# A change to a kernel

A Trainium2 kernel in raw Bass. Each change is traced through the code before it is run; then its result is given, and at the end why.

## The inputs

From the reference program:

~~~python
D_MODEL = 1024
BATCH = 1
SEQ = 1024
DEPTH = 1
D_MIX = 2 * D_MODEL
D_CONV = D_MIX // 2
D_LRU = D_MIX - D_CONV
CONV_GROUPS = 8
LRU_HEADS = 8
LRU_HEAD_DIM = D_LRU // LRU_HEADS
CONV_KERNEL = 31
SHORT_CONV = 4
LRU_C = 8.0
D_IN = 3 * D_CONV + 2 * D_LRU
EPS = 1e-6
GRID_W = 64
CTX_LEN = 256
N_MIXERS = 2
M_HEADS = 4
M_DV = D_MODEL // M_HEADS
M_DK = M_DV // 2
M_CHUNK = 128
M_PROJ = 2 * M_HEADS * M_DK + 2 * M_HEADS * M_DV + 4 * M_HEADS
F_GROUPS = 8
F_GROUP_DIM = D_MODEL // F_GROUPS
FFN_DIM = 2816
CONV_W = 3
_drawn_inputs = setup_inputs
def setup_inputs(seed=0):
    out = dict(first_inputs(seed))
    for name, value in second_inputs(seed + 1).items():
        if name != "x":
            out[name + "_2"] = value
    return out
def setup_inputs(seed=0):
    import zlib
    import numpy as np
    out = dict(_drawn_inputs(seed))
    spreads = {}
    factors = {'dw_b': 3.961,
     'cln_b': 6.651,
     'pw2_b': 3.675,
     'br': 8.0,
     'bi': 5.924,
     'ffn_conv_b_2': 7.823}
    for name, (base, spread) in spreads.items():
        noise = np.random.default_rng([zlib.crc32(name.encode()), seed]).standard_normal(out[name].shape)
        drawn = base * np.exp(spread * noise) if base else spread * noise
        out[name] = __import__('jax').numpy.asarray(drawn.astype(out[name].dtype))
    for name, factor in factors.items():
        out[name] = (out[name] * factor).astype(out[name].dtype)
    return out
~~~

## The kernel

This version passes the check below. Parts that the changes do not touch are left out, as marked.

~~~python
from contextlib import ExitStack
import concourse.bass as bass
from concourse import mybir
F32 = mybir.dt.float32
F32R = mybir.dt.float32r
ALU = mybir.AluOpType
ACT = mybir.ActivationFunctionType
ds = bass.ds
P = 128
EPS = 1e-6
BIG = 1e30
GRID = 64
def block_pair_kernel(nc, A, out):
    x, ctx = A["x"][0], A["ctx_2"][0]
    SEQ, D = x.shape
    CTX = ctx.shape[0]
    KD = D // P
    NT = SEQ // P
    NC = CTX // P
    TAPS = A["dw_w"].shape[1]
# ... lines 21 to 23 left out
    HEADS, DK, DV = 4, P, D // 4
    ALL = CTX + SEQ
    NCH = ALL // P
    HQ = HEADS * DK
    MP = A["m_in_w_2"].shape[2]
    GATE_ROW = MP - 4 * HEADS
    LRU_C = 8.0
    LOG1P_TERMS = 9
    VW = DV + 1
# ... lines 33 to 42 left out
    proj_d = dram("proj_d", [MP, ALL])
    lf_d = dram("lf_d", [2 * HEADS, ALL])
    rows_d = dram("rows_d", [5 * 2 * HEADS, ALL])
    h_d = dram("h_d", [2, SEQ, D])
    act_d = dram("act_d", [FFN, SEQ])
    stage_rows, col, fill = [], {}, [0]
# ... lines 49 to 51 left out
        col[name] = fill[0]
# ... lines 53 to 73 left out
    with ExitStack() as ctxs:
        def sb(name, shape, dt=F32):
            return ctxs.enter_context(nc.sbuf_tensor(name, shape, dt))
# ... lines 77 to 80 left out
        def share(total, *events):
            at_count = 0
            for name, n in events:
                shared[name] = (total, at_count)
                at_count += n
        share("x_high", ("xh_L1", KD), ("xh_G1", KD), ("xh_G2", KD), ("xh_G3", KD), ("xh_c", KD), ("xh_r", NT), ("xh_G6", KD), ("xh_G7", KF))
        share("x_low", ("xl_L1", KD), ("xl_G1", KD), ("xl_G2", KD), ("xl_G3", KD), ("xl_c", KD), ("xl_Gx", KD), ("xl_r", NT), ("xl_G6", KD), ("xl_G7", KF))
# ... lines 88 to 103 stand in the diff
        XL = sb("XL", [P, KD, SEQ], F32R)
        XCH = sb("XCH", [P, KD, CTX], F32R)
        XCL = sb("XCL", [P, KD, CTX], F32R)
        raw = [sb(f"raw{s}", [P, KD, P]) for s in range(2)]
        wh = [sb(f"wh{s}", [P, KD, P], F32R) for s in range(2)]
        wl = [sb(f"wl{s}", [P, KD, P], F32R) for s in range(2)]
        B1 = sb("B1", [P, KD, SEQ])
        B2 = sb("B2", [P, KD, SEQ])
        VP = SEQ + 32
        LP = SEQ + 4
        SCR = sb("SCR", [P, VP + LP + 5 * SEQ])
# ... lines 115 to 117 left out
        ident = sb("ident", [P, P])
        avg = sb("avg", [P, P])
        mask = [sb(f"mask{d}", [P, P]) for d in range(2)]
        CA = sb("CA", [P, KD, 4])
        MOD = sb("MOD", [P, 3 * KD])
        ADA = sb("ADA", [P, 6 * KD, 2])
        SC = sb("SC", [P, 9, KD])
        eps = sb("eps", [P, 1])
        small = sb("small", [P, 6, 16])
        mprev = sb("mprev", [36, NCH])
        PJc = sb("PJc", [P, NJ])
# ... lines 129 to 135 stand in the diff
        T = [SCR[:, 0:SEQ], SCR[:, VP:VP + SEQ]] + [SCR[:, VP + LP + SEQ * n:VP + LP + SEQ * (n + 1)] for n in range(5)]
        LS = T[0][:, 0:5 * 2 * HEADS * ALL // P].rearrange("p (q w) -> p q w", q=5)
        b2 = B2[:].rearrange("p k t -> p (k t)")
        b1 = B1[:].rearrange("p k t -> p (k t)")
        ls_t, sg_t, vc_t, th_t, cs_t = (b2[:, n * D:(n + 1) * D] for n in range(3, 8))
        ada_t = b2[:, 0:3 * D].rearrange("p (k n) -> p k n", k=KD)
# ... lines 142 to 147 stand in the diff
            return PV[:, col[name]:col[name] + n]
        RF, RI, RB, RM, RZ, RO = (b2[0:36, ALL * n:ALL * (n + 1)] for n in range(6))
# ... lines 150 to 164 stand in the diff
        gates_in = ev("gate_weights_landed")
        class Product:
            unit, tile = 0, 0
# ... lines 168 to 175 left out
        GcG, Gc = Product(1), Product(3 * HQ // P)
        GxG, Gx = Product(1), Product(GATE_ROW // P)
        G5 = Product(KD)
# ... lines 179 to 184 left out
        class Chain:
            def __init__(self, eng, name):
                self.eng, self.sem, self.base, self.i, self.n, self.k = eng, ev(name), 0, 0, 0, 0
            def loop(self, i, n):
                self.base, self.i, self.n, self.k = self.base + self.k, i, n, 0
            def done(self, times):
                assert self.k == self.n, (self.k, self.n)
                self.base, self.i, self.n, self.k = self.base + self.n * times, 0, 0, 0
            def sig(self, ins):
                self.k += 1
                ins.then_inc(self.sem, 1)
            def wait(self, back=0):
                self.eng.wait_ge(self.sem, self.i * self.n + (self.base + self.k - back))
            def link(self, ins):
                self.sig(ins)
# ... lines 200 to 205 stand in the diff
            def unit(U, slot, src, kc=KD, counted=False):
                sp.wait_ge(lo_done, U + 1)
                if counted:
                    sp.sem_inc(ev("sp_passed"), 1)
                sp.dma_start(raw[slot][:, 0:kc, :], src).then_inc(landed[slot], 16)
            def token_load(i, s, src):
# ... lines 212 to 214 left out
                sp.dma_start(T[1 + s], src).then_inc(ev(f"tok_in{s}"), 16)
            for name in BEGIN_AT_ONE:
                sp.sem_inc(ev(name), 1)
            sp.wait_ge(*at("stage_zero", 1))
            for t, r, n, src in stage_rows:
                sp.dma_start(SCR[r:r + n, t * P:(t + 1) * P], src).then_inc(ev("stage_in"), 16)
# ... lines 221 to 236 left out
            def l1_unit(j, pos):
                U = 6 * j + pos
                slot = pos % 2
# ... lines 240 to 322 left out
            W = ALL // 16
# ... lines 324 to 330 left out
            sp.dma_start(RI[0:HEADS, :], proj_d[GATE_ROW:GATE_ROW + HEADS, :]).then_inc(ev("rows_in"), 16)
            sp.dma_start(UN[0][32:32 + HEADS, :], proj_d[GATE_ROW + 2 * HEADS:GATE_ROW + 3 * HEADS, :]).then_inc(ev("rows_in"), 16)
# ... lines 333 to 341 left out
            unit(Gx.U + Gx.n - 1, 1, cols_of(m_in_w, 0, KD, (Gx.n - 1) * P))
            unit(G5.U, 0, cols_of(m_out_w, 0, KD, 0))
            proj_store(Gx.n - 2 + Gc.n + 2, 0, (Gx.n - 2) * P, CTX, ALL)
# ... lines 345 to 389 stand in the diff
            unit(G5.U + KD - 1, 1, cols_of(m_out_w, 0, KD, (KD - 1) * P))
            unit(G6.U, 0, cols_of(up_w, 0, KD, FFN))
            for s in range(2):
                sp.wait_ge(*at(f"x2_out{s}", 16 * KD // 2))
            sp.wait_ge(*at("read_free", NT))
# ... lines 395 to 398 left out
            def act_store(j):
                sp.wait_ge(*at("act_sb", j + 1))
                sp.dma_start(act_d[ds(P * j, P), :], T[2]).then_inc(ev("act_out"), 16)
# ... lines 402 to 429 left out
        def _(pool):
            step = Chain(pool, "pool_step")
            tt = nc.gpsimd.tensor_tensor
# ... lines 433 to 504 left out
            with pool.Fori(0, KD // 2) as i:
                for s in range(2):
# ... lines 507 to 509 left out
                    tt(T[4], T[4], T[3], ALU.add).then_inc(ev("ssq_ok"), 1)
                    tt(T[6], T[6], T[5], ALU.add).then_inc(ev("ssq_ok"), 1)
            low_tiles(GcG)
# ... lines 513 to 530 stand in the diff
            nc.gpsimd.memset(T[5], 0.0).then_inc(ev("xssq_zero"), 1)
            with pool.Fori(0, KD // 2) as i:
                for s in range(2):
# ... lines 534 to 536 left out
                    tt(T[4], T[4], T[3], ALU.add).then_inc(ev("yssq_ok"), 1)
            low_tiles(G6)
            for g in range(len(down)):
                last = g == len(down) - 1
# ... lines 541 to 551 left out
        def _(act):
# ... lines 553 to 691 left out
            with act.Fori(0, KD // 2) as i:
                for s in range(2):
# ... lines 694 to 698 left out
                    f(T[3], x1, ACT.Square).then_inc(ev("sq1"), 1)
                    f(T[5], x1, ACT.Square, scale=pcol("final_g", t)).then_inc(ev("sq_ok"), 1)
# ... lines 701 to 703 left out
            for k in range(KD):
                f(XCH[:, k, :], cn[:, k, :], ACT.Identity, scale=SC[:, 4, k:k + 1], bias=ADA[:, k, 1:2]).then_inc(ev("xh_c"), 1)
            act.wait_ge(*at("stat1_ps2", 1))
# ... lines 707 to 723 stand in the diff
                    one(0, 0, g.U + 3, PS[g.T % 2], taken[g.T % 2], (g.U + 1, 0))
            proj_tiles(GcG, 0, CTX, lambda t: pcol("gate_b"))
            proj_tiles(Gc, 1, CTX, lambda t: pcol("m_in_b", t + HEADS))
            proj_tiles(GxG, 1 + Gc.n, SEQ, lambda t: pcol("gate_b"))
# ... lines 728 to 773 stand in the diff
                    t = 2 * i + s
                    b = (G5.T + s) % 2
                    act.wait_ge(unit_used, 2 * i + (G5.U + s + 3))
                    f(B1[:, ds(t, 1), :].rearrange("p a t -> p (a t)"), PS[b][:], ACT.Copy).then_inc(ev("y_sb"), 1)
                    act.wait_ge(*at("yssq_ok", t + 1))
                    f(T[3], PS[b][:], ACT.Square).then_inc(ev("ysq_ok"), 1)
                    act.wait_ge(*at("y_sb", t + 1))
                    act.wait_ge(*at("ysq_ok", t + 1))
                    act.sem_inc(taken[b], 1)
            act.wait_ge(*at("stat2_ps", 1))
            f(T[6], PS[2][:], ACT.Sqrt, bias=eps[:]).then_inc(ev("n2_sd"), 1)
# ... lines 785 to 838 left out
        def _(pe):
            mm = nc.tensor.matmul
# ... lines 841 to 874 left out
            def token(i, s, both=True):
# ... lines 876 to 883 left out
                for k in range(KD):
                    last = nc.tensor.transpose(PS[2 + s][:, k * P:(k + 1) * P], T[3 + s][:, k * P:(k + 1) * P], ident[:])
# ... lines 886 to 894 left out
            for q in range(6):
                pe.wait_ge(*at(f"mod_in{q % 2}", 16 * (q // 2 + 1)))
                w = B2[:, 4 * (q % 2):4 * (q % 2) + 4, :].rearrange("p a (b n) -> p (a b) n", n=4 * P)
                for c in range(4):
                    for k in range(KD):
                        last = mm(PS[3][:, 8 * q + 2 * c:8 * q + 2 * c + 2], w[:, k, c * P:(c + 1) * P], CA[:, k, 0:2],
                                  start=(k == 0), stop=(k == KD - 1))
                last.then_inc(ev("mod_used"), 1)
            def ada(j, half):
                pe.wait_ge(*at("ada_in", 32 * j + 16 * (half + 1)))
                for c in range(3):
                    for k in range(KD):
                        last = mm(PS[3][:, 512 * half + 2 * c:512 * half + 2 * c + 2], ada_t[:, k, c * P:(c + 1) * P], CA[:, k, 2:4],
# ... lines 908 to 910 left out
            with pe.Fori(0, KD) as j:
# ... lines 912 to 918 left out
                for c, ps in enumerate((PS[2], PS[3])):
                    for n, (W, Y) in enumerate(((wh[0], xsH), (wl[0], xsH), (wh[0], xsL))):
                        for h in range(0, SEQ, 512):
                            last = mm(ps[:, h:h + 512], W[:, c, :], Y[:, h:h + 512], start=(n == 0), stop=(n == 2))
# ... lines 923 to 942 left out
            pe.wait_ge(*at("ada_sb", KD))
# ... lines 944 to 951 left out
            pe.wait_ge(*at("xl_c", KD))
            for g in (GcG, Gc):
                tiles(g, X=(XCH, XCL), n=CTX)
# ... lines 955 to 1011 stand in the diff
            stat(PS[2], T[4], "stat2_ps")
            pe.wait_ge(*at("xssq_ok", KD))
            stat(PS[3], T[5], "stat3_ps")
# ... lines 1015 to 1022 left out
            for t in range(NT):
                if t >= 2:
                    pe.wait_ge(*at("fin_sb", t - 1))
                for k in range(KD):
                    last = nc.tensor.transpose(PS[t % 2][:, k * P:(k + 1) * P], B1[:, k, t * P:(t + 1) * P], ident[:])
                last.then_inc(ev("out_ps"), 1)
        @block.vector
        def _(dve):
# ... lines 1031 to 1191 left out
            def g3(t, s, i, ps, tk):
                row = B2[:, ds(t, 1), :].rearrange("p a t -> p (a t)")
# ... lines 1194 to 1251 left out
            for q in range(5):
                reverse(UN[q], RQ[q])
            dve.sem_inc(ev("rows_sb"), 1)
# ... lines 1255 to 1325 stand in the diff
            for k in range(KD):
                dve.wait_ge(*at("y_sb", KD))
                step.link(V.tensor_tensor(B1[:, k, :], B1[:, k, :], T[6], ALU.mult))
                dve.wait_ge(*at(f"x2_in{k % 2}", 16 * (k // 2 + 1)))
                stt(out=B2[:, k, :], in0=B1[:, k, :], scalar=SC[:, 6, k:k + 1], in1=T[k % 2], op0=ALU.mult, op1=ALU.add).then_inc(ev("x3_sb"), 1)
# ... lines 1331 to 1333 left out
            dve.sem_inc(ev("n2_done"), 1)
# ... lines 1335 to 1367 left out
            for g, (k0, kc) in enumerate(down):
# ... lines 1369 to 1372 left out
                def down_evac(t, s, i, ps, tk, g=g):
                    row = B1[:, ds(t, 1), :].rearrange("p a t -> p (a t)")
                    ins = V.tensor_copy(row, ps[:]) if g == 0 else V.tensor_tensor(row, ps[:], row, ALU.add)
# ... lines 1376 to 1404 left out
~~~

## The check

Each version is built for the chip and then run in the instruction-level simulator with its race detector on. The run must end, and the outputs must be finite and agree with the reference within bounds. A version can fail by a data race, a semaphore race, a deadlock, NaN or inf, wrong values, a read of memory that it has not written, or a refusal by the build. The simulator fills memory that was never written with NaN and refuses most reads of bytes that still belong to an earlier tile.

## Change 1, to the kernel above

~~~diff
--- before.py
+++ after.py
@@ -88,16 +88,20 @@
         share("dve_stage", *((n, 1) for n in ("stage_zero", "pv", "pj", "mod_ok", "sc_ok", "var_ok", "n1_ms", "x1_used", "lf_sb", "rows_sb", "rec_zero", "n2_done")))
         share("pe_stage", *((n, 1) for n in ("stage_ps", "mean_ps", "var_ps", "stat1_ps", "stat1_ps2", "stat2_ps", "stat3_ps", "stat4_ps")))
         share("act_stage", *((n, 1) for n in ("lam_e", "ln_sd", "n1_sd1", "n1_sd2", "f_e", "n2_sd", "n3_sd", "n4_sd")))
+        for a, b, n in (("xsh", "w_ok", KD), ("xsl", "va_ok", KD), ("i_ok", "kw_ok", KD), ("r_ok", "t_ps", KD), ("th_ok", "e_ok", KD),
+                        ("m2", "q2_ok", KD), ("mult_ok", "d_ok", KD), ("lx_sb", "s_ps", KD), ("ls_sb", "den_ps", KD), ("a_ok", "num_ps", KD),
+                        ("rms0", "gate_ok", NT // 2 + 1), ("rms1", "hs_ok", NT // 2 + 1)):
+            share(f"{a}_then_{b}", (a, n), (b, 0))
         share("pool_stage", ("msum_zero", 1), ("pads_zero", 2), ("xssq_zero", 1))
         def ev(name):
             name = shared.get(name, (name, 0))[0]
             if name not in sems:
                 sems[name] = sem(name)
             return sems[name]
-        BEGIN_AT_ONE = ("ada_used", "cs_free0", "cs_free1", "res_free0", "res_free1", "read_free", "msum_ok", "num_ps", "xs_ok",
+        BEGIN_AT_ONE = ("ada_used", "cs_free0", "cs_free1", "res_free0", "res_free1", "read_free", "msum_ok", "xs_ok",
                         "ri_ps", "lru_out", "lru_y", "vpad_ok", "cs_out", "proj_out0", "proj_out1", "h_out0", "h_out1",
                         "ffn_conv", "ffn_silu", "act_sb", "xT_sb0", "xT_sb1", "xnT_sb0", "xnT_sb1", "xnT_pe0", "xnT_pe1",
-                        "xT_out0", "xT_out1", "cs_sb", "ada_sb", "p_ok", "num_free", "yT_ok", "act_out", "bx")
+                        "xT_out0", "xT_out1", "cs_sb", "ada_sb", "p_ok", "num_free", "yT_free0", "yT_free1", "act_out", "bx", "h_sb0", "h_sb1")
         def at(name, n):
             return ev(name), n + (1 if name in BEGIN_AT_ONE else shared.get(name, (name, 0))[1])
         XH = sb("XH", [P, KD, SEQ], F32R)
@@ -129,7 +133,7 @@
         PJd = sb("PJd", [P, NJ])
         PJa = sb("PJa", [P, NJ])
         lam4 = sb("lam4", [P, 4, KD])
-        cols = [sb(f"cols{d}", [P, 24]) for d in range(2)]
+        rec_t = [sb(f"rec{d}", [P, HEADS]) for d in range(2)]
         PS = [ctxs.enter_context(nc.psum_tensor(f"PS{b}", [P, SEQ], F32)) for b in range(4)]
         vpad = SCR[:, 0:VP]
         lxpad = SCR[:, VP:VP + LP]
@@ -142,6 +146,7 @@
         xsH = XCH[:].rearrange("p k t -> p (k t)")[:, 0:SEQ]
         xsL = XCL[:].rearrange("p k t -> p (k t)")[:, 0:SEQ]
         xs_t, r_t, i_t, a_t, msum_t = T[2:7]
+        HN = T[4:6]
         def pcol(name, k=0):
             return PV[:, ds(k + col[name], 1)]
         def pvec(name, n):
@@ -150,15 +155,33 @@
         UN = [b1[0:36, 2 * D + ALL * n:2 * D + ALL * (n + 1)] for n in range(4)] + [RB]
         RQ = [RI, RF, RO, RZ, RM]
         M = []
-        for flat in (b1, b2):
-            off, m = 0, {}
-            for name, n, k in (("q", HQ, HEADS), ("k", HQ, HEADS), ("v", D, D // P), ("M", HQ, HEADS), ("U", HQ, HEADS),
-                               ("kw", HQ, HEADS), ("va", HEADS * VW, HEADS), ("q2", HQ, HEADS), ("p", HQ, HEADS),
-                               ("h", D, HEADS), ("C", HEADS * VW, HEADS)):
-                m[name] = flat[:, off:off + n].rearrange("p (k n) -> p k n", k=k)
-                off += n
-            m["rows"] = flat[0:3 * HEADS, off:off + P]
+        for d, flat in enumerate((b1, b2)):
+            m = {}
+            def take(buf, off, *parts):
+                for name, n, k in parts:
+                    m[name] = buf[:, off:off + n].rearrange("p (k n) -> p k n", k=k)
+                    off += n
+                return off
+            loaded = [("q", HQ, HEADS), ("k", HQ, HEADS), ("v", D, D // P), ("U", HQ, HEADS), ("M", HQ, HEADS)]
+            n_loaded = sum(n for _, n, _ in loaded)
+            m["slots"] = []
+            for slot, (buf, off) in enumerate(((flat, 0), (SCR, d * n_loaded))):
+                end = take(buf, off, *loaded)
+                m["slots"].append({name: m[name] for name, _, _ in loaded} | {
+                    "qkv": buf[:, off:off + 2 * HQ + D].rearrange("p (k n) -> p k n", n=P),
+                    "kv": buf[:, off + HQ:off + 2 * HQ + D].rearrange("p (k n) -> p k n", n=P),
+                    "UM": buf[:, off + 2 * HQ + D:end].rearrange("p (k n) -> p k n", n=P)})
+            end = take(flat, n_loaded, ("kw", HQ, HEADS), ("va", HEADS * VW, HEADS), ("q2", HQ, HEADS), ("p", HQ, HEADS),
+                       ("h", D, HEADS), ("C", HEADS * VW, HEADS))
             M.append(m)
+        NCOL = 3 * 2 * HEADS
+        COLS = b1[:, end:end + NCH * NCOL].rearrange("p (c n) -> p c n", n=NCOL)
+        ECOL = b2[:, end:end + NCH * 4 * HEADS].rearrange("p (c n) -> p c n", n=4 * HEADS)
+        ROWS = b2[0:NCOL, n_loaded + HQ:n_loaded + HQ + ALL]
+        def chunk_of(n, d):
+            if isinstance(n, int):
+                return n if d == 0 else (NC - 1 - n if n < NC else NC + NCH - 1 - n)
+            return n if d == 0 else n * -1 + (NC + NCH - 1)
         landed = [sem("landed0"), sem("landed1")]
         hi_done, lo_done, unit_used = sem("hi_done"), sem("lo_done"), sem("unit_used")
         taken = [sem("psum_taken0"), sem("psum_taken1")]
@@ -200,6 +223,28 @@
                 self.wait()
         def bc(a, n):
             return a.rearrange("p (h o) -> p h o", o=1).to_broadcast([a.shape[0], a.shape[1], n])
+        def recurrence(eng, prepare, heads, step=None, steps=0):
+            def pair(k, at4, seq, seq_next, more=True):
+                nxt = at4 + 1
+                if more:
+                    prepare(k + nxt // 4, nxt % 4 // 2, nxt % 2, seq_next)
+                heads(k, at4 // 2, at4 % 2, seq)
+            assert NC == 2 and NT % 2 == 0
+            prepare(0, 0, 0, False)
+            for u in range(4):
+                pair(0, u, False, u == 3)
+            with eng.Fori(0, NT // 2 - 1) as i:
+                if step:
+                    step.loop(i, steps)
+                for u in range(4):
+                    pair(i + 1, u, True, True)
+            if step:
+                step.done(NT // 2 - 1)
+            for u in range(4):
+                pair(NCH // 2 - 1, u, True, True, u < 3)
+        def indices(k, slot, d):
+            n, x = 2 * k + slot, 4 * k + (2 * slot + d)
+            return n, x, n + -NC, x + -2 * NC
         block = ctxs.enter_context(nc.Block())
         @block.sync
         def _(sp):
@@ -345,45 +390,55 @@
             proj_store(Gx.n - 1 + Gc.n + 2, 1, (Gx.n - 1) * P, CTX, ALL)
             sp.wait_ge(*at("rows_sb", 1))
             for q, (f, b) in enumerate(zip(RQ, UN)):
-                sp.dma_start(rows_d[q * 2 * HEADS:q * 2 * HEADS + HEADS, :], f[0:HEADS, :]).then_inc(ev("rows_out"), 16)
-                sp.dma_start(rows_d[q * 2 * HEADS + HEADS:(q + 1) * 2 * HEADS, :], b[32:32 + HEADS, :]).then_inc(ev("rows_out"), 16)
+                for d, r in enumerate((f[0:HEADS, :], b[32:32 + HEADS, :])):
+                    row = (2 * q + d) * HEADS if q < 3 else NCOL + (2 * d + q - 3) * HEADS
+                    sp.dma_start(rows_d[row:row + HEADS, :], r).then_inc(ev("rows_out"), 16)
             sp.wait_ge(*at("rows_out", 16 * 10))
             for s in range(2):
                 sp.wait_ge(*at(f"proj_out{s}", 16 * (1 + (Gc.n + Gx.n) // 2)))
-            def chunk_load(n, d, c, first=False, outputs=True):
-                m = M[d]
-                if not first:
-                    sp.wait_ge(*at(f"chunk_free{d}", n))
-                def load(dst, src, name="chunk_in"):
-                    sp.dma_start(dst, src).then_inc(ev(f"{name}{d}"), 16)
-                for dst, r0, k in ((m["k"], HQ, HEADS), (m["v"], 2 * HQ, D // P)):
-                    load(dst, proj_d[r0:r0 + k * P, :].rearrange("(h p) t -> p h t", p=P)[:, :, ds(c, P)])
-                for q in range(3):
-                    r = q * 2 * HEADS + d * HEADS
-                    load(m["rows"][q * HEADS:(q + 1) * HEADS, :], rows_d[r:r + HEADS, ds(c, P)])
-                for q, dst in ((3, m["U"]), (4, m["M"])):
-                    r = q * 2 * HEADS + d * HEADS
-                    load(dst, rows_d[r:r + HEADS, ds(c, P)].rearrange("(o h) t -> o h t", o=1).to_broadcast([P, HEADS, P]))
-                if outputs:
-                    load(m["q"], proj_d[0:HQ, :].rearrange("(h p) t -> p h t", p=P)[:, :, ds(c, P)], "q_in")
-            for j in range(NC):
-                chunk_load(j, 0, j * P, j == 0, False)
-                chunk_load(j, 1, (NC - 1 - j) * P, j == 0, False)
-            with sp.Fori(0, NT) as j:
-                chunk_load(j + NC, 0, j * P + CTX)
-                chunk_load(j + NC, 1, j * (-P) + (ALL - P))
+            sp.dma_start(ROWS, rows_d[0:NCOL, :]).then_inc(ev("gate_rows_in"), 16)
+            def chunk_load(n, d, slot, outputs=True):
+                m = M[d]["slots"][slot]
+                if not isinstance(n, int) or n >= 2:
+                    sp.wait_ge(*at(f"chunk_free{d}", n + -1))
+                c = chunk_of(n, d) * P
+                r0 = 0 if outputs else HQ
+                sp.dma_start(m["qkv" if outputs else "kv"],
+                             proj_d[r0:2 * HQ + D, :].rearrange("(h p) t -> p h t", p=P)[:, :, ds(c, P)]).then_inc(ev(f"chunk_in{d}{slot}"), 16)
+                r = NCOL + 2 * HEADS * d
+                sp.dma_start(m["UM"], rows_d[r:r + 2 * HEADS, ds(c, P)].rearrange("(o h) t -> o h t", o=1)
+                             .to_broadcast([P, 2 * HEADS, P])).then_inc(ev(f"chunk_in{d}{slot}"), 16)
+            def h_store(j, d):
+                sp.wait_ge(*at(f"h_sb{d}", j + 1))
+                sp.dma_start(h_d[d][ds((chunk_of(j + NC, d) + -NC) * P, P), :], M[d]["h"].rearrange("p h e -> p (h e)")).then_inc(ev(f"h_out{d}"), 16)
+            for n in range(4):
                 for d in range(2):
-                    sp.wait_ge(*at(f"h_sb{d}", j + 1))
-                    t = j * P if d == 0 else j * (-P) + (SEQ - P)
-                    sp.dma_start(h_d[d][ds(t, P), :], M[d]["h"].rearrange("p h e -> p (h e)")).then_inc(ev(f"h_out{d}"), 16)
+                    chunk_load(n, d, n % 2, n >= NC)
+            with sp.Fori(0, NT // 2 - 1) as i:
+                for u in range(2):
+                    for d in range(2):
+                        h_store(2 * i + u, d)
+                        chunk_load(2 * i + (u + NC + 2), d, u)
+            for j in range(NT - 2, NT):
+                for d in range(2):
+                    h_store(j, d)
+            def read_load(c, s, free=None):
+                o = T[s].rearrange("p (k t) -> p k t", k=KD)
+                if free is not None:
+                    sp.wait_ge(*at("hs_ok", free))
+                for d, B in enumerate((B1, B2)):
+                    sp.dma_start(B[:, ds(c, 1), :], h_d[d].rearrange("(c p) e -> p c e", p=P)[:, ds(c, 1), :]).then_inc(ev(f"h_in{s}"), 16)
+                if free is not None:
+                    sp.wait_ge(*at("read_free", free))
+                sp.dma_start(o, proj_d[GATE_ROW - D:GATE_ROW, :].rearrange("(k p) t -> p k t", p=P)[:, :, ds(P * c + CTX, P)]).then_inc(ev(f"o_in{s}"), 16)
             for d in range(2):
                 sp.wait_ge(*at(f"h_out{d}", 16 * NT))
-            with sp.Fori(0, NT) as c:
-                sp.wait_ge(*at("read_free", c))
-                sp.dma_start(T[0], h_d[0][ds(P * c, P), :]).then_inc(ev("read_in"), 16)
-                sp.dma_start(T[1], h_d[1][ds(P * c, P), :]).then_inc(ev("read_in"), 16)
-                sp.dma_start(T[2].rearrange("p (k t) -> p k t", k=KD),
-                             proj_d[GATE_ROW - D:GATE_ROW, :].rearrange("(k p) t -> p k t", p=P)[:, :, ds(P * c + CTX, P)]).then_inc(ev("read_in"), 16)
+                sp.wait_ge(*at(f"chunk_free{d}", NCH))
+            for s in range(2):
+                read_load(s, s)
+            with sp.Fori(0, NT // 2 - 1) as i:
+                for s in range(2):
+                    read_load(2 * i + s + 2, s, 2 * i + s + 1)
             with sp.Fori(0, (KD - 2) // 2) as i:
                 for s in range(2):
                     unit(G5.U + 1 + 2 * i + s, 1 - s, cols_of(m_out_w, 0, KD, 2 * P * i + (1 + s) * P))
@@ -513,18 +568,20 @@
             low_tiles(Gc)
             low_tiles(GxG)
             low_tiles(Gx)
-            def q2(j, d):
-                pool.wait_ge(*at(f"q_in{d}", 16 * (j + 1)))
-                pool.wait_ge(*at("w_ok", 2 * NC + 2 * j + d + 1))
-                pool.wait_ge(*at("num_ps", HEADS * (2 * j + d)))
-                tt(M[d]["q2"], M[d]["q"], M[d]["U"], ALU.mult).then_inc(ev("q2_ok"), 1)
-            with pool.Fori(0, NT) as j:
-                for d in range(2):
-                    q2(j, d)
-            with pool.Fori(0, NT) as c:
-                pool.wait_ge(*at("so_ok", c + 1))
-                o = T[2].rearrange("p (k t) -> p k t", k=KD)
-                tt(o, o, bc(pvec("m_norm_g_2", KD), P), ALU.mult).then_inc(ev("gate_ok"), 1)
+            def q2(j, d, slot):
+                m = M[d]["slots"][slot]
+                pool.wait_ge(*at("w_ok", 2 * j + (2 * NC + d + 1)))
+                pool.wait_ge(*at("dc_ps", HEADS * 2 * j + HEADS * (2 * NC + d - 1)))
+                tt(M[d]["q2"], m["q"], m["U"], ALU.mult).then_inc(ev("q2_ok"), 1)
+            with pool.Fori(0, NT // 2) as i:
+                for u in range(2):
+                    for d in range(2):
+                        q2(2 * i + u, d, u)
+            with pool.Fori(0, NT // 2) as i:
+                for s in range(2):
+                    pool.wait_ge(*at(f"o_in{s}", 16 * i + 16))
+                    o = T[s].rearrange("p (k t) -> p k t", k=KD)
+                    tt(o, o, bc(pvec("m_norm_g_2", KD), P), ALU.mult).then_inc(ev("gate_ok"), 1)
             pool.wait_ge(*at("read_free", NT))
             pool.wait_ge(*at("xl_r", NT))
             nc.gpsimd.memset(T[4], 0.0).then_inc(ev("yssq_ok"), 1)
@@ -707,17 +764,18 @@
             f(T[3], PS[2][:], ACT.Sqrt, bias=eps[:]).then_inc(ev("n1_sd1"), 1)
             act.wait_ge(*at("n1_ms", 1))
             f(T[3], T[1], ACT.Sqrt, bias=eps[:]).then_inc(ev("n1_sd2"), 1)
-            def proj_tiles(g, n0, width, bias):
+            def proj_tiles(g, n0, width, bias, first=0, end=None, fn=ACT.Identity):
                 def one(t, par, u_wait, ps, tk, hi_args):
                     s = (n0 + par) % 2
                     high_at(*hi_args)
                     act.wait_ge(unit_used, u_wait)
                     act.wait_ge(*at(f"proj_out{s}", 8 * t + 8 * (n0 - s)))
-                    f(B1[:, s, 0:width], ps[:, 0:width], ACT.Identity, bias=bias(t)).then_inc(ev("proj_sb"), 1)
+                    f(B1[:, s, 0:width], ps[:, 0:width], fn, bias=bias(t)).then_inc(ev("proj_sb"), 1)
                     act.wait_ge(*at("proj_sb", t + (n0 + 1)))
                     act.sem_inc(tk, 1)
+                end = end or g.n
                 if g.n >= 2:
-                    with act.Fori(0, g.n // 2) as i:
+                    with act.Fori(first // 2, end // 2) as i:
                         for s in range(2):
                             one(2 * i + s, s, 2 * i + (g.U + s + 3), PS[(g.T + s) % 2], taken[(g.T + s) % 2], (g.U + 1 + s, i))
                 else:
@@ -728,46 +786,54 @@
             act.wait_ge(*at("f_in", 32))
             step.link(f(LS[:, 1, :], LS[:, 0, :], ACT.Abs))
             f(LS[:, 1, :], LS[:, 1, :], ACT.Exp, scale=-1.0).then_inc(ev("f_e"), 1)
-            proj_tiles(Gx, 2 + Gc.n, SEQ, lambda t: pcol("m_in_b", t))
-            def chunk(q, n, d, j=None):
-                m = M[d]
-                act.wait_ge(*at(f"chunk_in{d}", 112 * n + 112))
+            proj_tiles(Gx, 2 + Gc.n, SEQ, lambda t: pcol("m_in_b", t), 0, Gx.n - KD)
+            proj_tiles(Gx, 2 + Gc.n, SEQ, lambda t: pcol("m_in_b", t), Gx.n - KD, Gx.n, ACT.Sigmoid)
+            act.wait_ge(*at("cols_sb", 1))
+            f(ECOL, COLS[:, :, 2 * HEADS:NCOL], ACT.Exp).then_inc(ev("ecol"), 1)
+            def weights(k, slot, d, seq):
+                m = M[d]["slots"][slot]
+                n, x, j, y = indices(k, slot, d)
+                act.wait_ge(*at(f"chunk_in{d}{slot}", 32 * k + 32))
                 f(m["U"], m["U"], ACT.Exp).then_inc(ev("w_ok"), 1)
-                act.wait_ge(*at("t_ps", q + 1))
+                if seq:
+                    act.wait_ge(*at("d_ok", y + 1))
+                    f(m["M"], m["M"], ACT.Exp, scale=-1.0).then_inc(ev("e_ok"), 1)
+                act.wait_ge(*at("t_ps", x + 1))
                 act.wait_ge(*at("rec_zero", 1))
-                f(m["va"][:, :, 0:DV], PS[1][:].rearrange("p (h e) -> p h e", h=HEADS), ACT.Copy).then_inc(ev("va_ok"), 1)
-                act.wait_ge(*at("cols_sb", q + 1))
-                f(cols[d][:, 12:20], cols[d][:, 4:12], ACT.Exp).then_inc(ev("eg_ok"), 1)
-                if j is not None:
-                    x = 2 * j + d
-                    act.wait_ge(*at("d_ok", x + 1))
-                    f(m["M"], m["M"], ACT.Exp, scale=-1.0).then_inc(ev("e_ok"), 1)
-                    for h in range(HEADS):
-                        act.wait_ge(*at("rec_ok", HEADS * x + h + 1))
-                        if h == 0:
-                            act.wait_ge(*at(f"h_out{d}", 16 * j))
-                        bank = (PS[2][:, 512:512 + DV], PS[3][:, 0:DV])[h % 2]
-                        f(m["h"][:, h, :], bank, ACT.Copy, scale=cols[d][:, 20 + h:21 + h]).then_inc(ev("num_free"), 1)
-                    act.wait_ge(*at("num_free", HEADS * x + HEADS))
-                    act.sem_inc(ev(f"h_sb{d}"), 1)
-            for n in range(NC):
-                for d in range(2):
-                    chunk(2 * n + d, n, d)
-            with act.Fori(0, NT) as j:
-                for d in range(2):
-                    chunk(2 * j + (2 * NC + d), j + NC, d, j)
-            with act.Fori(0, NT) as c:
-                step.loop(c, 1)
-                act.wait_ge(*at("read_in", 48 * c + 48))
-                f(T[2], T[2], ACT.Sigmoid).then_inc(ev("so_ok"), 1)
+                f(M[d]["va"][:, :, 0:DV], PS[1][:].rearrange("p (h e) -> p h e", h=HEADS), ACT.Copy).then_inc(ev("va_ok"), 1)
+            def heads(k, slot, d, seq):
+                if not seq:
+                    return
+                n, x, j, y = indices(k, slot, d)
+                act.wait_ge(*at("rec_ok", y + 1))
+                act.wait_ge(*at(f"h_out{d}", 16 * j))
+                for h in range(HEADS):
+                    act.wait_ge(*at("num_ps", HEADS * y + (h // 2 * 2 + 2)))
+                    f(M[d]["h"][:, h, :], PS[3][:, DV * h:DV * (h + 1)], ACT.Copy, scale=rec_t[d][:, h:h + 1]).then_inc(ev("num_free"), 1)
+                act.wait_ge(*at("num_free", HEADS * y + HEADS))
+                act.sem_inc(ev(f"h_sb{d}"), 1)
+            recurrence(act, weights, heads)
+            def read_ssq(c):
                 act.wait_ge(*at("hs_ok", c + 1))
                 for h in range(HEADS):
-                    ins = f(T[3][:, h * DV:(h + 1) * DV], T[0][:, h * DV:(h + 1) * DV], ACT.Square, accum_out=small[:, 3, h:h + 1])
+                    e = slice(h * DV, (h + 1) * DV)
+                    ins = f(B2[:, ds(c, 1), e].rearrange("p a e -> p (a e)"), B1[:, ds(c, 1), e].rearrange("p a e -> p (a e)"), ACT.Square,
+                            accum_out=small[:, 3, h:h + 1])
                 step.link(ins)
                 f(small[:, 4, 0:HEADS], small[:, 3, 0:HEADS], ACT.Sqrt, scale=1.0 / DV, bias=eps[:]).then_inc(ev("hrms"), 1)
+            def read_high(c, s):
                 act.wait_ge(*at("yT_ok", c + 1))
-                f(XH[:, :, ds(P * c, P)], T[5].rearrange("p (k t) -> p k t", k=KD), ACT.Copy).then_inc(ev("xh_r"), 1)
-            step.done(NT)
+                f(XH[:, :, ds(P * c, P)], T[2 + s].rearrange("p (k t) -> p k t", k=KD), ACT.Copy).then_inc(ev("xh_r"), 1)
+            read_ssq(0)
+            read_ssq(1)
+            with act.Fori(0, NT // 2 - 1) as i:
+                step.loop(i, 2)
+                for s in range(2):
+                    read_ssq(2 * i + s + 2)
+                    read_high(2 * i + s, s)
+            step.done(NT // 2 - 1)
+            read_high(NT - 2, 0)
+            read_high(NT - 1, 1)
             with act.Fori(0, KD // 2) as i:
                 for s in range(2):
                     high_at(G5.U + 1 + s, i)
@@ -955,57 +1021,71 @@
             pe.wait_ge(*at("xl_Gx", KD))
             tiles(GxG)
             tiles(Gx)
-            NUM = [PS[2][:, 512:512 + VW], PS[3][:, 0:VW]]
-            DC = [PS[3][:, 512:512 + VW], PS[0][:, 512:512 + VW]]
-            def chunk(q, n, d, j=None):
-                m = M[d]
-                pe.wait_ge(*at(f"chunk_in{d}", 112 * n + 112))
-                pe.wait_ge(*at("kw_ok", q))
-                pe.wait_ge(*at("va_ok", q))
-                pe.wait_ge(*at("c_ok", HEADS * q))
+            DC = [PS[2][:, 512:512 + VW], PS[0][:, 512:512 + VW]]
+            DEN = PS[0][:, SEQ - HEADS:SEQ]
+            pe.wait_ge(taken[0], (G5.T + 1) // 2 + 1)
+            pe.wait_ge(taken[1], G5.T // 2 + 1)
+            pe.wait_ge(*at("gate_rows_in", 16))
+            for c in range(NCH):
+                last = nc.tensor.transpose(PS[1][:, NCOL * c:NCOL * (c + 1)], ROWS[:, P * c:P * (c + 1)], ident[0:NCOL, 0:NCOL])
+            last.then_inc(ev("cols_ps"), 1)
+            def transposes(k, slot, d, seq):
+                m = M[d]["slots"][slot]
+                n, x, j, y = indices(k, slot, d)
+                pe.wait_ge(*at(f"chunk_in{d}{slot}", 32 * k + 32))
+                if isinstance(x, int) and x == 0:
+                    pe.wait_ge(*at("cols_sb", 1))
+                pe.wait_ge(*at("kw_ok", x))
                 for h in range(HEADS):
                     nc.tensor.transpose(PS[0][:, h * P:(h + 1) * P], m["k"][:, h, :], ident[:])
+                pe.wait_ge(*at("va_ok", x))
                 for h in range(D // P):
-                    nc.tensor.transpose(PS[1][:, h * P:(h + 1) * P], m["v"][:, h, :], ident[:])
-                nc.tensor.transpose(PS[0][:, 512:512 + 3 * HEADS], m["rows"], ident[0:3 * HEADS, 0:3 * HEADS]).then_inc(ev("t_ps"), 1)
-                if j is not None:
-                    x = 2 * j + d
-                    pe.wait_ge(*at(f"q_in{d}", 16 * j + 16))
-                    pe.wait_ge(*at("p_ok", x))
+                    last = nc.tensor.transpose(PS[1][:, h * P:(h + 1) * P], m["v"][:, h, :], ident[:])
+                last.then_inc(ev("t_ps"), 1)
+                if seq:
+                    if not (isinstance(y, int) and y == 0):
+                        pe.wait_ge(*at("p_ok", y))
                     for h in range(HEADS):
                         last = mm(PS[2][:, h * P:(h + 1) * P], m["k"][:, h, :], m["q"][:, h, :], start=True, stop=True)
                     last.then_inc(ev("s_ps"), 1)
-                    pe.wait_ge(*at("p_ok", x + 1))
-                    pe.wait_ge(*at("q2_ok", x + 1))
-                pe.wait_ge(*at("va_ok", q + 1))
-                pe.wait_ge(*at("kw_ok", q + 1))
+            def heads(k, slot, d, seq):
+                m = M[d]
+                n, x, j, y = indices(k, slot, d)
+                pe.wait_ge(*at("va_ok", x + 1))
+                pe.wait_ge(*at("kw_ok", x + 1))
+                if seq:
+                    pe.wait_ge(*at("p_ok", y + 1))
+                    pe.wait_ge(*at("q2_ok", y + 1))
+                    pe.wait_ge(*at("c_ok", HEADS * x))
+                    for h in range(HEADS):
+                        mm(DEN[:, h:h + 1], m["p"][:, h, :], m["va"][:, h, DV:VW], start=True, stop=False)
+                        last = mm(DEN[:, h:h + 1], m["q2"][:, h, :], m["C"][:, h, DV:VW], start=False, stop=True)
+                    last.then_inc(ev("den_ps"), 1)
+                    pe.wait_ge(*at("num_free", HEADS * y))
                 for h in range(HEADS):
-                    if j is not None:
-                        if h >= 2:
-                            pe.wait_ge(*at("num_free", HEADS * x + h - 1))
-                        else:
-                            pe.wait_ge(*at("num_free", HEADS * x))
-                        mm(NUM[h % 2], m["p"][:, h, :], m["va"][:, h, :], start=True, stop=False)
-                        mm(NUM[h % 2], m["q2"][:, h, :], m["C"][:, h, :], start=False, stop=True).then_inc(ev("num_ps"), 1)
+                    if seq:
+                        num = PS[3][:, DV * h:DV * (h + 1)]
+                        mm(num, m["p"][:, h, :], m["va"][:, h, 0:DV], start=True, stop=False)
+                        mm(num, m["q2"][:, h, :], m["C"][:, h, 0:DV], start=False, stop=True).then_inc(ev("num_ps"), 1)
                     if h >= 2:
-                        pe.wait_ge(*at("c_ok", HEADS * q + h - 1))
+                        pe.wait_ge(*at("c_ok", HEADS * x + (h - 1)))
+                    elif not seq:
+                        pe.wait_ge(*at("c_ok", HEADS * x))
+                    elif h == 1:
+                        pe.wait_ge(*at("rec_ok", y + 1))
                     mm(DC[h % 2], m["kw"][:, h, :], m["va"][:, h, :], start=True, stop=True).then_inc(ev("dc_ps"), 1)
-            pe.wait_ge(taken[0], (G5.T + 1) // 2 + 1)
-            pe.wait_ge(taken[1], G5.T // 2 + 1)
-            pe.wait_ge(*at("rec_zero", 1))
-            for n in range(NC):
-                for d in range(2):
-                    chunk(2 * n + d, n, d)
-            with pe.Fori(0, NT) as j:
-                for d in range(2):
-                    chunk(2 * j + (2 * NC + d), j + NC, d, j)
+            recurrence(pe, transposes, heads)
             pe.wait_ge(*at("c_ok", HEADS * 2 * NCH))
-            with pe.Fori(0, NT) as c:
-                pe.wait_ge(*at("hn_ok", c + 1))
-                pe.wait_ge(*at("yT_ok", c))
-                for k in range(KD):
-                    last = nc.tensor.transpose(PS[0][:, k * P:(k + 1) * P], T[4][:, k * P:(k + 1) * P], ident[:])
-                last.then_inc(ev("hT_ps"), 1)
+            pe.wait_ge(*at("kw_ok", 2 * NCH))
+            with pe.Fori(0, NT // 2) as i:
+                for s in range(2):
+                    c = 2 * i + s
+                    pe.wait_ge(*at("hn_ok", c + 1))
+                    pe.wait_ge(*at(f"yT_free{s}", i))
+                    for k in range(KD):
+                        last = nc.tensor.transpose(PS[s][:, k * P:(k + 1) * P],
+                                                   HN[s][:, k * P:(k + 1) * P], ident[:])
+                    last.then_inc(ev("hT_ps"), 1)
             pe.wait_ge(*at("xl_r", NT))
             tiles(G5)
             pe.wait_ge(*at("yssq_ok", KD + 1))
@@ -1255,71 +1335,87 @@
             dve.wait_ge(*at("rows_out", 16 * 10))
             for s in range(2):
                 dve.wait_ge(*at(f"proj_out{s}", 16 * (1 + (Gc.n + Gx.n) // 2)))
+            dve.wait_ge(*at("cols_ps", 1))
+            V.tensor_copy(COLS, PS[1][:, 0:NCH * NCOL].rearrange("p (c n) -> p c n", n=NCOL)).then_inc(ev("cols_sb"), 1)
             for d in range(2):
                 step.link(V.memset(M[d]["C"], 0.0))
                 step.link(V.memset(M[d]["va"][:, :, DV:VW], 1.0))
             dve.sem_inc(ev("rec_zero"), 1)
-            NUM = [PS[2][:, 512:512 + VW], PS[3][:, 0:VW]]
-            DC = [PS[3][:, 512:512 + VW], PS[0][:, 512:512 + VW]]
-            def chunk(q, n, d, j=None):
-                m = M[d]
-                a, en, eg, rec = cols[d][:, 0:4], cols[d][:, 12:16], cols[d][:, 16:20], cols[d][:, 20:24]
-                dve.wait_ge(*at("t_ps", q + 1))
-                V.tensor_copy(cols[d][:, 0:12], PS[0][:, 512:512 + 3 * HEADS]).then_inc(ev("cols_sb"), 1)
-                if j is not None:
-                    x = 2 * j + d
-                    dve.wait_ge(*at(f"chunk_in{d}", 112 * n + 112))
-                    dve.wait_ge(*at("cols_sb", q + 1))
-                    step.link(V.tensor_tensor(m["M"], m["M"], bc(a, P), ALU.subtract))
+            dve.wait_ge(*at("cols_sb", 1))
+            dve.wait_ge(*at("ecol", 1))
+            step.link(V.tensor_scalar(ECOL[:, :, 0:2 * HEADS], ECOL[:, :, 0:2 * HEADS], float(DK) ** 0.5, None, ALU.mult))
+            DC = [PS[2][:, 512:512 + VW], PS[0][:, 512:512 + VW]]
+            DEN = PS[0][:, SEQ - HEADS:SEQ]
+            def col(cols, q, n, d):
+                return cols[:, ds(chunk_of(n, d), 1), (2 * q + d) * HEADS:(2 * q + d + 1) * HEADS].rearrange("p a h -> p (a h)")
+            def weigh(k, slot, d, seq):
+                m, w = M[d]["slots"][slot], M[d]
+                n, x, j, y = indices(k, slot, d)
+                if seq:
+                    dve.wait_ge(*at(f"chunk_in{d}{slot}", 32 * k + 32))
+                    step.link(V.tensor_tensor(m["M"], m["M"], bc(col(COLS, 0, n, d), P), ALU.subtract))
                     stt(out=m["M"], in0=m["M"], scalar=0.0, in1=mask[d][:].rearrange("p (o t) -> p o t", o=1).to_broadcast([P, HEADS, P]), op0=ALU.max, op1=ALU.add).then_inc(ev("d_ok"), 1)
-                dve.wait_ge(*at("eg_ok", q + 1))
-                V.tensor_tensor(m["kw"], PS[0][:, 0:HQ].rearrange("p (h n) -> p h n", h=HEADS), bc(eg, P), ALU.mult).then_inc(ev("kw_ok"), 1)
-                if j is not None:
-                    step.link(V.tensor_scalar(en, en, float(DK) ** 0.5, None, ALU.mult))
-                    dve.wait_ge(*at("s_ps", x + 1))
-                    dve.wait_ge(*at("e_ok", x + 1))
-                    V.tensor_tensor(m["p"], PS[2][:, 0:HQ].rearrange("p (h n) -> p h n", h=HEADS), m["M"], ALU.mult).then_inc(ev("p_ok"), 1)
+                dve.wait_ge(*at("t_ps", x + 1))
+                V.tensor_tensor(w["kw"], PS[0][:, 0:HQ].rearrange("p (h n) -> p h n", h=HEADS), bc(col(ECOL, 1, n, d), P), ALU.mult).then_inc(ev("kw_ok"), 1)
+                if seq:
+                    dve.wait_ge(*at("s_ps", y + 1))
+                    dve.wait_ge(*at("e_ok", y + 1))
+                    V.tensor_tensor(w["p"], PS[2][:, 0:HQ].rearrange("p (h n) -> p h n", h=HEADS), m["M"], ALU.mult).then_inc(ev("p_ok"), 1)
+            def heads(k, slot, d, seq):
+                n, x, j, y = indices(k, slot, d)
+                if seq:
+                    dve.wait_ge(*at("den_ps", y + 1))
+                    dve.wait_ge(*at(f"h_sb{d}", j))
+                    r = rec_t[d][:]
+                    step.link(stt(out=r, in0=DEN, scalar=-1.0, in1=col(ECOL, 0, n, d), op0=ALU.mult, op1=ALU.max))
+                    step.link(V.tensor_tensor(r, DEN, r, ALU.max))
+                    V.reciprocal(r, r).then_inc(ev("rec_ok"), 1)
                 last = P - 1 if d == 0 else 0
-                dve.wait_ge(*at("w_ok", q + 1))
+                dve.wait_ge(*at("w_ok", x + 1))
                 for h in range(HEADS):
-                    if j is not None:
-                        dve.wait_ge(*at("num_ps", HEADS * x + h + 1))
-                        den, r = NUM[h % 2][:, DV:VW], rec[:, h:h + 1]
-                        step.link(V.tensor_scalar(r, den, -1.0, en[:, h:h + 1], ALU.mult, ALU.max))
-                        step.link(V.tensor_tensor(r, den, r, ALU.max))
-                        V.reciprocal(rec[:, h:h + 1], rec[:, h:h + 1]).then_inc(ev("rec_ok"), 1)
-                    dve.wait_ge(*at("dc_ps", HEADS * q + h + 1))
-                    dve.wait_ge(*at("c_ok", HEADS * q + h))
-                    stt(out=m["C"][:, h, :], in0=m["C"][:, h, :], scalar=m["U"][:, h, last:last + 1], in1=DC[h % 2],
+                    dve.wait_ge(*at("dc_ps", HEADS * x + (h + 1)))
+                    C = M[d]["C"][:, h, :]
+                    stt(out=C, in0=C, scalar=M[d]["slots"][slot]["U"][:, h, last:last + 1], in1=DC[h % 2],
                         op0=ALU.mult, op1=ALU.add).then_inc(ev("c_ok"), 1)
-                dve.wait_ge(*at("c_ok", HEADS * q + HEADS))
+                dve.wait_ge(*at("c_ok", HEADS * x + HEADS))
                 dve.sem_inc(ev(f"chunk_free{d}"), 1)
-            for n in range(NC):
-                for d in range(2):
-                    chunk(2 * n + d, n, d)
-            with dve.Fori(0, NT) as j:
-                step.loop(j, 2 * (2 + 2 * HEADS))
-                for d in range(2):
-                    chunk(2 * j + (2 * NC + d), j + NC, d, j)
-            step.done(NT)
-            with dve.Fori(0, NT) as c:
-                step.loop(c, 2)
-                dve.wait_ge(*at("read_in", 48 * c + 48))
-                V.tensor_tensor(T[0], T[0], T[1], ALU.add).then_inc(ev("hs_ok"), 1)
+            recurrence(dve, weigh, heads, step, 4 * 3)
+            def read_sum(c, s, i):
+                dve.wait_ge(*at(f"h_in{s}", 32 * i + 32))
+                row = B1[:, ds(c, 1), :]
+                V.tensor_tensor(row, row, B2[:, ds(c, 1), :], ALU.add).then_inc(ev("hs_ok"), 1)
+            def read_norm(c, s, i):
                 dve.wait_ge(*at("hrms", c + 1))
                 step.link(V.reciprocal(small[:, 5, 0:HEADS], small[:, 4, 0:HEADS]))
                 dve.wait_ge(*at("hs_ok", c + 1))
-                V.tensor_tensor(T[4].rearrange("p (h e) -> p h e", h=HEADS), T[0].rearrange("p (h e) -> p h e", h=HEADS),
+                if not isinstance(c, int) or c >= 2:
+                    dve.wait_ge(*at("hT_ps", c + -1))
+                V.tensor_tensor(HN[s].rearrange("p (h e) -> p h e", h=HEADS), B1[:, ds(c, 1), :].rearrange("p a (h e) -> p (a h) e", h=HEADS),
                                 bc(small[:, 5, 0:HEADS], DV), ALU.mult).then_inc(ev("hn_ok"), 1)
+            def read_gate(c, s):
                 dve.wait_ge(*at("hT_ps", c + 1))
                 dve.wait_ge(*at("gate_ok", c + 1))
-                V.tensor_tensor(T[5], PS[0][:], T[2], ALU.mult).then_inc(ev("yT_ok"), 1)
+                V.tensor_tensor(T[2 + s], PS[s][:], T[s], ALU.mult).then_inc(ev("yT_ok"), 1)
+                dve.wait_ge(*at("yT_ok", c + 1))
+                dve.sem_inc(ev(f"yT_free{s}"), 1)
+                dve.sem_inc(ev("read_free"), 1)
                 dve.wait_ge(*at("xh_r", c + 1))
-                step.link(V.tensor_tensor(XL[:, :, ds(P * c, P)], T[5].rearrange("p (k t) -> p k t", k=KD),
-                                          XH[:, :, ds(P * c, P)].bitcast(F32), ALU.subtract))
-                dve.sem_inc(ev("xl_r"), 1)
-                dve.sem_inc(ev("read_free"), 1)
-            step.done(NT)
+                V.tensor_tensor(XL[:, :, ds(P * c, P)], T[2 + s].rearrange("p (k t) -> p k t", k=KD),
+                                XH[:, :, ds(P * c, P)].bitcast(F32), ALU.subtract).then_inc(ev("xl_r"), 1)
+                dve.wait_ge(*at("xl_r", c + 1))
+            read_sum(0, 0, 0)
+            read_norm(0, 0, 0)
+            read_sum(1, 1, 0)
+            read_norm(1, 1, 0)
+            with dve.Fori(0, NT // 2 - 1) as i:
+                step.loop(i, 2)
+                for s in range(2):
+                    read_sum(2 * i + s + 2, s, i + 1)
+                    read_gate(2 * i + s, s)
+                    read_norm(2 * i + s + 2, s, i + 1)
+            step.done(NT // 2 - 1)
+            read_gate(NT - 2, 0)
+            read_gate(NT - 1, 1)
             dve.wait_ge(*at("n2_sd", 1))
             step.link(V.reciprocal(T[6], T[6]))
             dve.wait_ge(*at("xssq_zero", 1))
~~~

### Trace

Step 1. Hunks in order.
- 88: twelve semaphores shared as `a_then_b`. `num_ps` and `yT_ok` leave `BEGIN_AT_ONE`; `yT_free0/1` and `h_sb0/1` enter.
- 129, 142, 150: `cols` becomes `rec_t`. `HN`, two input slots per direction (slot 1 in `SCR`), `COLS`, `ECOL`, `ROWS` and `chunk_of` are new.
- 200: `recurrence` and `indices`, a pipeline one step ahead.
- 345 (SP): new row order in `rows_d`, `ROWS` load, merged chunk loads, `h_store`, `read_load` into B1/B2 rows and T[0]/T[1].
- 513 (Pool): `q2` is guarded by `dc_ps`; the gate multiply uses T[s].
- 707, 728 (Act): Sigmoid moves into the projection; `weights`, `heads`, `read_ssq`, `read_high`.
- 955 (PE): all gate columns are transposed once; DEN in PS[0], NUM over PS[3], DC in PS[2]/PS[0].
- 1255 (DVE): `weigh`, `heads`, and a pipelined read phase.

Step 2. Layout. The loaded part is 512+512+1024+512+512 = 3072. The remainder is 512+1028+512+512+1024+1028 = 4616, so `end` = 7688. COLS takes 240, to 7928; ECOL takes 160, to 7848; both are under 8192. SCR has 1056+1028+5120 = 7204 columns and slot 1 needs 6144. UN ends at 2048+4*1280 = 7168, below COLS. ROWS is b2 3584..4864, over direction 1's `va` and `q2`. Does the ones memset of `va` destroy ROWS early? DVE first does `dve.wait_ge(*at("cols_ps", 1))`, after the PE reads, so no.

Step 3. Row order. For q<3 the row is (2q+d)*4, in 0..23. q=3,4 go to 24,28 (d=0) and 32,36 (d=1). The UM load takes 8 rows from 24+8d: U, then M, matching `loaded`. ECOL is exp of columns 8:24; `col(ECOL, 0)` gives q=1 and `col(ECOL, 1)` gives q=2, the former `en` and `eg`. The sqrt(DK) scale covers 0:8, exactly q=1. `chunk_of` backward gives 1,0 for n=0,1 and 9..2 for n=2..9, as before.

Step 4. Shared counts. `at("kw_ok", 0)` waits for KD, hence for all `i_ok` increments. `num_ps` would lose the +1 if it stayed in both tables; it was removed. `rms0/1` use NT//2+1 = 5: four sequence tiles and one context tile per slot would give 5, though the increments are in lines left out. The loops incrementing the other `a` names are also left out.

Step 5. `recurrence`. Heads run x=0..3 (k=0), then k=1,2,3 in the loop, then k=4: 20 in all. Prepares run x=0, 1..4, 5..16, 17..19. DVE chain count per loop trip: four `weigh` links plus eight in `heads` = 12, equal to `4 * 3`.

Step 6. Slot reuse. `chunk_load(n)` waits for `chunk_free` n-1, so chunk n-2, the last user of that slot, is done. Could Pool still read q, or DVE read M? PE `heads` waits `q2_ok` and `p_ok` before the DC matmuls, and `chunk_free` follows those. `chunk_in` reaches 32k+32 with only that slot's two DMAs in flight. SP loads n=0..3, then 4..9 in three trips; h stores 0..5, then 6,7.

Step 7. PSUM by bank. PS[0] bank 0 holds the k transposes, guarded by `kw_ok` x. Bank 1 holds DC[1] (512..768) and DEN (1020..1023). DEN writes wait `c_ok` 4x, so no DVE read of DC[1] remains. DC[1] at h=1 waits `rec_ok` y+1, after DEN is read. h=2 and h=3 wait c_ok 4x+1 and 4x+2. PS[1] waits `va_ok` x and, at x=0, `cols_sb`. PS[2] bank 0 (S) waits `p_ok`; bank 1 is DC[0]. PS[3] bank 0 is read only after `num_ps` 4y+2, when both its heads are written, and bank 1 after 4y+4; PE reuses it after `num_free` 4y. Each DEN column and NUM group completes before the next `start=True`. The Trainium skill's PSUM page says that such a start clears bits over the whole bank, not data; no group is open across one.

Step 8. `va`, `kw`, `p` have one copy per direction. PE program order is transposes(x), heads(x-1), with heads(x-2) earlier; the skill's TensorE page says that matmuls complete in order, so `t_ps` x+1 shows heads(x-2) finished. `q2` waits `dc_ps` 4(x-1), also covering x-2. C is rewritten only after `dc_ps` for its head, behind the NUM and all DEN matmuls. `rec_t` rewriting waits `h_sb` j; `h` rewriting waits `h_out` 16j.

Step 9. Deadlock? Act weights(x+1) needs `d_ok` and `t_ps`; PE transposes(x+1) need kw, va, p of x, all made in prepare(x); DVE weigh(x+1) needs those transposes and `e_ok`. PE heads(x) then needs `rec_ok`, whose inputs are `den_ps` and an older `h_sb`. No cycle forms.

Step 10. Sigmoid range: Gx.n = 3072/128 = 24, and o rows 2048..3071 are tiles 16..23. `Fori(8, 12)` keeps i absolute, so the `unit_used` and `proj_out` waits match the first part (0..8).

Step 11. Read phase. SP waits both `h_out` totals and `chunk_free` NCH before loading over B1, B2 and SCR. Load c waits `hs_ok` c-1, then `read_free` c-1, so T[s] of c-2 is free. Does Act's sqrt for c=1 overwrite `small[:, 4]` before DVE reads it for c=0? `read_ssq(1)` waits `hs_ok` 2, incremented after the linked reciprocal of `read_norm(0)`: closed. `small[:, 3]` is protected by the same chain through `hrms`. HN[s] waits `hT_ps` c-1, PS[s] waits `yT_free{s}` i, and T[2+s] is released by `xh_r` and `xl_r`.

Step 12. Read-phase progress: DVE sum(c+2) needs a load that waits only on sums through c. Act ssq(c+2) precedes high(c), and gate(c) follows sum(c+2). Both chains count 2 links per trip. After c=7, T[3] is rewritten by Act only after `yssq_ok`, whose memset waits `xl_r` NT.

Step 13. Operands: DEN is the only PSUM input of each DVE instruction that reads it. Pool touches SBUF only. The local `def col` in DVE leaves `pcol` and `pvec` on the outer dictionary; any direct use in DVE's omitted lines is unseen. The source of the `x2_out` stores, which could matter for SCR, is also in lines left out.

Step 14. Weighing. No printed line yields a fault. The riskiest new access is DC[1] in the bank DVE reads for DEN, closed by `pe.wait_ge(*at("rec_ok", y + 1))`. The residual risk lies in the shared counts and SCR's earlier readers. The forecast is that the version should pass.

Verdict before the run: it passes the check (chance of passing: 83 in 100).

### Result

The version passed the check.

## Why change 1 passed

A near version failed with a semaphore race:

~~~text
SemaphoreRace: DVE (I-6984) waits for semaphore $186 h_in0 >= 32, which can be met by SP (I-738) (incremented it to 16), SP (I-739) (incremented it to 32) and also by SP (I-763) (incremented it to 48), SP (I-770) (incremented it to 64): on hardware the wait may pass after either.
~~~

From that version to this one:

~~~diff
--- before.py
+++ after.py
@@ -425,4 +425,6 @@
             def read_load(c, s, free=None):
                 o = T[s].rearrange("p (k t) -> p k t", k=KD)
+                if free is not None:
+                    sp.wait_ge(*at("hs_ok", free))
                 for d, B in enumerate((B1, B2)):
                     sp.dma_start(B[:, ds(c, 1), :], h_d[d].rearrange("(c p) e -> p c e", p=P)[:, ds(c, 1), :]).then_inc(ev(f"h_in{s}"), 16)
~~~

The place most easily broken is the semaphore shared by successive row loads. `read_load` puts two DMAs on `h_in{s}`, and DVE waits for `32 * i + 32`. Row 2 uses the same `h_in0` as row 0. It lands in other B1 and B2 rows, so its bytes need no guard, but its counts do.

The line that holds is `sp.wait_ge(*at("hs_ok", free))` before those DMAs. For c=2, `free` is 1. `hs_ok` counts one only when `read_sum(0)` has finished, so DVE is already past `h_in0 >= 32` before either increment for row 2 is issued.

The near version lacks just this wait. Its `read_free` wait stands after the two h DMAs, ahead of the o load only. The message shows the result: I-6984's wait for 32 could be met by I-738 and I-739, and also by I-763 (48) and I-770 (64), which fit row 2's pair.

The deciding rule is in the message: an increment that a wait does not count must be ordered after the wait or after the increments that it counts. The Trainium skill's DMA page gives the chip's reason: engines of one DMA finish separately, so a later DMA's early increments can fill the count while an earlier one has not fully landed. The near version's behaviour on a chip: not run.

The trace in hindsight. The forecast was right. Step 11 recorded the deciding wait, "Load c waits `hs_ok` c-1", but used it for slot reuse and never asked which increments could meet `h_in`; step 14 ranked DC[1] instead.

Step 4 is false: "`num_ps` would lose the +1". `at` tests `BEGIN_AT_ONE` first, so it would keep the +1 and lose the shared offset KD = 8.

Step 12 is false: "a load that waits only on sums through c". In the loop, from c=1, SP first passes the previous o load's `read_free` wait, for gates through c-1. DVE does those gates before sum(c+2), so no cycle.

Steps 4 and 13 rested partly on left-out lines; the pass settles their shared counts and SCR's readers for the simulator.

To carry over. When pipelined loads reuse one DMA semaphore for successive rows, check that the issuer waits for proof that the consumer has passed the earlier count or that the earlier loads have landed, even where the rows occupy different bytes.
